# A change to a kernel

A Trainium2 kernel in Tile. Each change is traced through the code before it is run; then its result is given, and at the end why.

## The inputs

From the reference program:

~~~python
D_MODEL = 1024
BATCH = 1
SEQ = 1024
DEPTH = 2
HEAD_DIM = 64
N_HEADS_GDN = D_MODEL // 2 // HEAD_DIM
N_HEADS_RWKV = D_MODEL // 2 // HEAD_DIM
W_GDN = N_HEADS_GDN * HEAD_DIM
W_RWKV = N_HEADS_RWKV * HEAD_DIM
CONV_WIDTH = 4
GDN_CHUNK = 64
RWKV_DECAY_LORA = 64
RWKV_ICLR_LORA = 64
RWKV_GATE_LORA = 128
RWKV_GN_EPS = 64e-5
RWKV_IN = 3 * W_RWKV + RWKV_DECAY_LORA + RWKV_ICLR_LORA + RWKV_GATE_LORA
AB_IN = 4 * W_GDN + 2 * N_HEADS_GDN + RWKV_IN
AB_SPLITS = [3 * W_GDN, 4 * W_GDN, 4 * W_GDN + N_HEADS_GDN, 4 * W_GDN + 2 * N_HEADS_GDN]
RWKV_SPLITS = [W_RWKV, 2 * W_RWKV, 3 * W_RWKV, 3 * W_RWKV + RWKV_DECAY_LORA,
               3 * W_RWKV + RWKV_DECAY_LORA + RWKV_ICLR_LORA]
N_HEADS_RET = 8
RET_KEY_DIM = D_MODEL // N_HEADS_RET
RET_VAL_DIM = 2 * RET_KEY_DIM
W_RET_V = N_HEADS_RET * RET_VAL_DIM
RET_IN = 2 * D_MODEL + 2 * W_RET_V
RET_SPLITS = [D_MODEL, 2 * D_MODEL, 2 * D_MODEL + W_RET_V]
RET_CHUNK = 128
RET_GN_EPS = 1e-6
D_FF = 4 * D_MODEL
~~~

The reference program's inputs, by name, type and shape:

~~~text
x: float32 [1, 1024, 1024]
norm_mix_pre: float32 [2, 1024]
norm_mix_post: float32 [2, 1024]
norm_mlp_pre: float32 [2, 1024]
norm_mlp_post: float32 [2, 1024]
mlp_w_up: float32 [2, 1024, 4096]
mlp_w_down: float32 [2, 4096, 1024]
ab_w_in: float32 [1, 1024, 3856]
gdn_conv_w: float32 [1, 4, 1536]
gdn_a_log: float32 [1, 8]
gdn_dt_bias: float32 [1, 8]
gdn_norm_w: float32 [1, 64]
rwkv_mu: float32 [1, 1792]
rwkv_w0: float32 [1, 512]
rwkv_w2: float32 [1, 64, 512]
rwkv_a0: float32 [1, 512]
rwkv_a2: float32 [1, 64, 512]
rwkv_g2: float32 [1, 128, 512]
rwkv_k_k: float32 [1, 512]
rwkv_k_a: float32 [1, 512]
rwkv_r_k: float32 [1, 8, 64]
rwkv_ln_w: float32 [1, 512]
rwkv_ln_b: float32 [1, 512]
ab_w_out: float32 [1, 1024, 1024]
ret_w_in: float32 [1, 1024, 6144]
ret_gn_w: float32 [1, 2048]
ret_w_out: float32 [1, 2048, 1024]
~~~

## The kernel

This version passes the check below. Parts that the changes do not touch are left out, as marked.

~~~python
import math
from contextlib import ExitStack
from itertools import count
import numpy as np
import concourse.bass as bass
import concourse.tile as tile
from concourse import mybir
from concourse._compat import with_exitstack
F32 = mybir.dt.float32
F32R = mybir.dt.float32r
BF16 = mybir.dt.bfloat16
I32 = mybir.dt.int32
# ... lines 13 to 16 left out
P = 128
D = 1024
T = 1024
KT = D // P
HT = 512
# ... lines 22 to 24 left out
NH_RET = 8
# ... lines 26 to 32 left out
C_SIN = C_COS + T
C_ABV = C_SIN + T
# ... lines 35 to 37 left out
class Region:
    def __init__(self, pool, *spans):
        self.pool, self.open = pool, []
        self.free = [(lo, hi) for a, b in spans for lo, hi in zip(PIECES, PIECES[1:]) if a <= lo and hi <= b]
    def area(self, bufs=1):
        return Area(self, bufs)
    def cut(self, n, dt):
        n = -(-n // 8) * 8
        fits = [o for o in self.open if o[1] == dt and o[0].shape[1] - o[2] >= n]
        if fits:
            o = min(fits, key=lambda o: o[0].shape[1] - o[2])
        else:
            lo, hi = next(f for f in self.free if 256 * (f[1] - f[0]) >= n)
            self.free.remove((lo, hi))
            o = [self.pool.tile([P, 256 * (hi - lo)], dt, tag=f"piece{lo}", name=f"piece{lo}_{next(COUNT)}"), dt, 0]
            self.open.append(o)
        o[2] += n
        return o[0][:, o[2] - n : o[2]]
class Area:
    def __init__(self, region, bufs):
        self.region, self.bufs, self.rings = region, bufs, {}
    def take(self, shape, tag, dt, bufs=None):
        n = int(np.prod(shape[1:]))
        if tag not in self.rings:
            self.rings[tag] = [self.region.cut(n, dt) for _ in range(bufs or self.bufs)]
        ring = self.rings[tag]
        buf = ring.pop(0)
        ring.append(buf)
        v = buf[:, 0:n]
        if len(shape) == 2:
            return v
        names = "abcd"[: len(shape) - 1]
        return v.rearrange(f"p ({' '.join(names)}) -> p {' '.join(names)}", **dict(zip(names, shape[1:])))
class Banks:
    def __init__(self, banks):
        self.banks = list(banks)
    def area(self, bufs):
        return Area(self, bufs)
    def cut(self, n, dt):
        return self.banks.pop(0)
@with_exitstack
def hybrid_block_kernel(
# ... lines 80 to 82 left out
    norms: bass.AP,
    mlp_w_up: bass.AP,
    mlp_w_down: bass.AP,
    ab_w_in: bass.AP,
    ab_w_out: bass.AP,
    ret_w_in: bass.AP,
    ret_w_out: bass.AP,
    vecs: bass.AP,
    gdn_a_log: bass.AP,
    gdn_dt_bias: bass.AP,
    rwkv_w2: bass.AP,
    rwkv_a2: bass.AP,
    rwkv_g2: bass.AP,
    cst: bass.AP,
    out: bass.AP,
):
    nc = tc.nc
    PE, ACT, DVE, POOL, SP = nc.tensor, nc.scalar, nc.vector, nc.gpsimd, nc.sync
    PSUM = bass.MemoryType.PSUM
    uid = [0]
    def mk(pool, shape, tag, dt=F32, **kw):
        if isinstance(pool, Area):
            return pool.take(shape, tag, dt, **kw)
        uid[0] += 1
        return pool.tile(shape, dt, tag=tag, name=f"{tag}_{uid[0]}", **kw)
    glob = ctx.enter_context(tc.tile_pool(name="glob", bufs=1))
    tiny = ctx.enter_context(tc.tile_pool(name="tiny", bufs=4))
    dram = ctx.enter_context(tc.tile_pool(name="dram", bufs=1, space=bass.MemoryType.DRAM))
    sbuf = ctx.enter_context(tc.tile_pool(name="sbuf", bufs=1))
    psum = ctx.enter_context(tc.tile_pool(name="psum", bufs=1, space=PSUM))
    banks = [mk(psum, [P, HT], f"bank{i}") for i in range(8)]
    def region(*spans):
        return Region(sbuf, *spans)
    def bank_area(*ids):
        return Banks([banks[i] for i in ids]).area(len(ids))
    def rows(ap):
        return [ap[t * P : (t + 1) * P, :] for t in range(8)]
    h1, h2, h3 = ([mk(dram, [P, D], f"h{i}_{t}") for t in range(8)] for i in (1, 2, 3))
# ... lines 121 to 126 stand in the diff
    vec = mk(glob, [P, V_N], "vec")
    def value(gen):
        while True:
            try:
                next(gen)
            except StopIteration as e:
                return e.value
    spent = [0.0]
    def mm(ps, lhsT, rhs, start, stop):
        PE.matmul(ps, lhsT, rhs, start=start, stop=stop)
        n = max(256, int(np.prod(rhs.shape[1:])) * (1 if rhs.dtype == F32R else 2))
        spent[0] += n / 2400 * (1 if rhs.dtype == F32R else 2)
    wp = [region((32, 40)).area(2), None]
    def weight_area(a, b):
        wp[1] = region((a, b)).area((b - a) // 8)
    def load_w(src, inner, parts=None, eng=DVE):
        raw = mk(wp[0], [P, D], "wr")
        SP.dma_start(raw.rearrange("p (k c) -> p k c", c=inner), src)
        return split_w(raw, inner, eng, parts)
    def split_w(raw, inner, eng=DVE, parts=None):
        hi = mk(parts or wp[1], [P, D], "wh", F32R)
        lo = mk(parts or wp[1], [P, D], "wl", F32R)
        ACT.copy(hi, raw)
        eng.tensor_tensor(out=lo, in0=raw, in1=hi, op=ALU.subtract)
        return hi.rearrange("p (k c) -> p k c", c=inner), lo.rearrange("p (k c) -> p k c", c=inner)
    def col_tile(w, c0, parts=None, eng=DVE):
        return load_w(w[:, c0 : c0 + P].rearrange("(k p) c -> p k c", p=P), P, parts, eng)
    def proj(ps, w, u):
        wh, wl = w
        for k in range(KT):
            mm(ps, wh[:, k, :], u[0][k], k == 0, False)
            mm(ps, wh[:, k, :], u[1][k], False, False)
            mm(ps, wl[:, k, :], u[0][k], False, k == KT - 1)
    def rsqrt(s, n):
        y = mk(tiny, [P, n], f"rs_y{n}")
        t = mk(tiny, [P, n], f"rs_t{n}")
        DVE.tensor_scalar(out=t.bitcast(I32), in0=s.bitcast(I32), scalar1=1, scalar2=None, op0=ALU.logical_shift_right)
        DVE.tensor_scalar(
            out=y.bitcast(I32), in0=t.bitcast(I32), scalar1=-1.0, scalar2=float(0x5F3759DF), op0=ALU.mult, op1=ALU.add
        )
        for _ in range(3):
            DVE.tensor_tensor(out=t, in0=y, in1=y, op=ALU.mult)
            DVE.scalar_tensor_tensor(out=t, in0=t, scalar=-0.5, in1=s, op0=ALU.mult, op1=ALU.mult)
            DVE.scalar_tensor_tensor(out=y, in0=t, scalar=1.5, in1=y, op0=ALU.add, op1=ALU.mult)
        return y
    def load_row(pool, ap, n, tag, **kw):
        t = mk(pool, [P, n], tag, **kw)
        SP.dma_start(t, ap.partition_broadcast(P))
        return t
    def rms(xt, junk):
        ss = mk(tiny, [P, 1], "ms")
        ACT.activation(junk, xt, AF.Square, accum_out=ss)
        r = mk(tiny, [P, 1], "mr")
        t = mk(tiny, [P, 1], "mt")
        ACT.activation(r, ss, AF.Sqrt, scale=1.0 / D, bias=eps)
        DVE.tensor_scalar(out=ss, in0=ss, scalar1=1.0 / D, scalar2=EPS, op0=ALU.mult, op1=ALU.add)
        DVE.reciprocal(r, r)
        DVE.tensor_tensor(out=t, in0=r, in1=r, op=ALU.mult)
        DVE.scalar_tensor_tensor(out=t, in0=t, scalar=-0.5, in1=ss, op0=ALU.mult, op1=ALU.mult)
        DVE.scalar_tensor_tensor(out=r, in0=t, scalar=1.5, in1=r, op0=ALU.add, op1=ALU.mult)
        return r
    def post_norm(nrm, nu, f, res, dst, t, wb, junk):
        xt = mk(nrm, [P, D], "nx")
        SP.dma_start(xt, res[t])
        u = mk(nu, [P, D], "nu", bufs=1)
        r = rms(f, u) if junk is None else None
        POOL.tensor_tensor(out=u, in0=f, in1=wb, op=ALU.mult)
        r = r or rms(f, junk)
        DVE.scalar_tensor_tensor(out=xt, in0=u, scalar=r, in1=xt, op0=ALU.mult, op1=ALU.add)
        SP.dma_start(dst[t], xt)
        return xt
    def pre_norm(u, xt, wb, psp, sink):
        r = rms(xt, u)
        DVE.scalar_tensor_tensor(out=u, in0=xt, scalar=r, in1=wb, op0=ALU.mult, op1=ALU.mult)
        yield
        for g in range(2):
            ps = mk(psp[0], [P, 4, P], psp[1])
            for j in range(4):
                k = 4 * g + j
                PE.transpose(ps[:, j, :], u[:, k * P : (k + 1) * P], ident)
            sink(g, ps)
    def pair(pool, name):
        return [[mk(pool, [P, 4, HT], f"{name}{n}{g}", F32R) for g in range(2)] for n in "HL"]
    def tiles(u):
        return [[x[k // 4][:, k % 4, :] for k in range(KT)] for x in u]
    def to_pair(u, t):
        tt = slice(t * P, t * P + P)
        def sink(g, ps):
            ACT.copy(u[0][g][:, :, tt], ps)
            DVE.tensor_tensor(out=u[1][g][:, :, tt], in0=ps, in1=u[0][g][:, :, tt], op=ALU.subtract)
        return sink
    def to_dram(stage, tag, t, **kw):
        s = mk(stage, [P, KT, P], tag, **kw)
        def sink(g, ps):
            ACT.copy(s[:, 4 * g : 4 * g + 4, :], ps)
            if g:
                SP.dma_start(ud[t // 4][:, :, t % 4 * P : t % 4 * P + P], s)
        return sink
    def load_u(u, hf):
        for q in range(4):
            raw = mk(wp[0], [P, D], "wr").rearrange("p (k t) -> p k t", k=2)
            SP.dma_start(raw, ud[hf][:, 2 * q : 2 * q + 2, :])
            k = slice(2 * (q % 2), 2 * (q % 2) + 2)
            split_act(u[0][q // 2][:, k, :], u[1][q // 2][:, k, :], raw)
    def split_act(hi, lo, y):
        ACT.copy(hi, y)
        DVE.tensor_tensor(out=lo, in0=y, in1=hi, op=ALU.subtract)
    def bc(ap, n):
        sh = list(ap.shape)
        return ap.unsqueeze(len(sh)).to_broadcast(sh + [n])
    def layer0(meanwhile):
        with ExitStack() as es:
            up = region((0, 32)).area()
# ... lines 240 to 242 left out
            ug = pair(up, "u")
            nrm = region((156, 204)).area(2)
# ... lines 245 to 255 left out
            wb = load_row(nrm, norms[0], D, "wrow", bufs=1)
# ... lines 257 to 266 left out
            def fetch():
                c0 = next(todo, None)
                if c0 is None:
                    return
                raw = mk(wp[0], [P, D], "wr")
                n = 16 if c0 == 2048 else P
                SP.dma_start(
                    raw[:, 0 : KT * n].rearrange("p (k c) -> p k c", c=n),
                    ab_w_in[:, c0 : c0 + n].rearrange("(k p) c -> p k c", p=P),
                )
                ahead.append([c0, raw])
            def ready():
                for a in ahead:
                    if len(a) == 2 and a[0] == 2048:
                        w = mk(wp[1], [P, D], "wh", F32R)[:, 0 : KT * 32].rearrange("p (k c) -> p k c", c=32)
                        raw = a[1][:, 0 : KT * 16].rearrange("p (k c) -> p k c", c=16)
# ... lines 283 to 292 left out
            for t in range(8):
                sink = to_pair(ug, t) if t < 4 else to_dram(nrm, "st", t)
# ... lines 295 to 305 left out
            us = tiles(ug)
# ... lines 307 to 368 left out
            def project(c0, steps):
                a = ahead.pop(0)
                assert a[0] == c0
                wh, wl = a[2]
# ... lines 373 to 385 left out
            def shifted(i, hf, tag, steps, bufs=None):
                ps = yield from project(2064 + P * i, steps)
                xs = mk(fm, [P, HT], tag, bufs=bufs or (4 if tag == "x" else 2))
                mu = vec[:, V_MU + i : V_MU + i + 1]
# ... lines 390 to 426 left out
            def small(hf, r):
# ... lines 428 to 440 left out
                sh = [P, NCH, 8]
# ... lines 442 to 444 left out
                tmp = mk(fm, [P, 5, NCH, 8], "kk", bufs=1)
# ... lines 446 to 486 left out
            def base_inverse(dm, r):
# ... lines 488 to 494 left out
                tmp = mk(pp, [P, 128], "Xt", bufs=1)
# ... lines 496 to 654 left out
            def rwkv_c(p, hf, r):
                par = 0
                S = S_r[p]
# ... lines 658 to 662 left out
                for j in range(NCH):
                    M3 = []
                    for hd in range(2):
                        hr = slice(64 * hd, 64 * hd + 64)
                        sl = slice(j * P, j * P + P)
# ... lines 668 to 675 left out
                    first, final = hf == 0 and j == 0, hf == 1 and j == NCH - 1
# ... lines 677 to 725 left out
                rs = rsqrt(s, 8)
# ... lines 727 to 744 left out
            def gdn_a(p, hf, sm, r):
# ... lines 746 to 802 left out
                def query2():
                    squares(1)
                    rs = rsqrt(ss.rearrange("p a b -> p (a b)"), 16)
# ... lines 806 to 820 left out
                for dst, f in ((MT, kf), (AT, qf)):
                    for hd in range(2):
                        hr = slice(64 * hd, 64 * hd + 64)
                        ps = mk(psb, [P, NCH, P], "ab")
                        for j in range(NCH):
                            sl = slice(j * P, j * P + P)
# ... lines 827 to 839 left out
            def gdn_c(p, hf, r):
                par = 1
                S = S_g[p]
# ... lines 843 to 847 left out
                for j in range(NCH):
                    first, final = hf == 0 and j == 0, hf == 1 and j == NCH - 1
# ... lines 850 to 890 left out
                DVE.tensor_scalar(out=s, in0=s, scalar1=1.0 / 64, scalar2=EPS, op0=ALU.mult, op1=ALU.add)
                rs = rsqrt(s, 8)
                DVE.tensor_tensor(out=rs, in0=rs, in1=cq, op=ALU.mult)
                DVE.tensor_tensor(
                    out=heads(O), in0=heads(O), in1=bc(rs.rearrange("p (j h) -> p j h", h=2), 64), op=ALU.mult
# ... lines 896 to 905 left out
                else:
                    SP.dma_start(yd[hf][p], y)
            sms = [{}, {}]
            last = {}
            def stage_a(kind, p, hf, r):
                if kind == 0 and p == 0:
                    if hf:
                        ug = pair(up, "u")
                        for k in range(KT):
                            raw = mk(fm, [P, HT], "x", bufs=4)
                            SP.dma_start(raw, ud[hf][:, k, :])
                            split_act(ug[0][k // 4][:, k % 4, :], ug[1][k // 4][:, k % 4, :], raw)
                            yield
                        us[:] = tiles(ug)
                    yield from small(hf, sms[hf])
                yield from (gdn_a if kind else rwkv_a)(p, hf, sms[hf], r)
            def stage_b(kind, p, hf, r):
                yield from base_inverse(r["dm"], r)
            def stage_c(kind, p, hf, r):
                yield from (gdn_c if kind else rwkv_c)(p, hf, r)
            def weave(units, stages, waits, keep):
# ... lines 927 to 931 left out
                while live or n < len(units):
                    if free and n < len(units) and n - keep in ended and (n < 2 or "go" in units[n - 2][3]):
                        live.append([now, 0, n, stages[0](*units[n])])
# ... lines 935 to 938 left out
                    _, k, i, gen = t
                    now = max(now, t[0])
                    before = spent[0]
                    wait = next(gen, gen)
                    now += spent[0] - before
                    if wait is not gen:
                        t[0] = now + (waits[k] if wait is None else wait)
# ... lines 946 to 948 left out
                    if k + 1 < len(stages):
                        live.append([max(now, t[0]), k + 1, i, stages[k + 1](*units[i])])
                    else:
                        ended.add(i)
            units = [(kind, p, hf, {}) for hf in range(2) for p in range(4) for kind in range(2)]
            weave(units, (stage_a, stage_b, stage_c), (0.3, 0.5, 3.1), 4)
            order = ((0, 1), (4, 5), (2, 6), (3, 7))
            for hf in range(2):
                yg = pair(up, "u")
                yH, yL = tiles(yg)
                for k in (k for ks in order for k in ks):
                    y = last.get((hf, k))
                    if y is None:
                        y = mk(fm, [P, HT], "x", bufs=4)
                        SP.dma_start(y, yd[hf][k])
                    split_act(yH[k], yL[k], y)
                def weights(ks, c):
                    src = ab_w_out[:, HT * c : HT * c + HT].rearrange("(k p) c -> p k c", p=P)
                    return load_w(src[:, ks[0] : ks[1] + 1 : ks[1] - ks[0]], HT)
                def part(ps, t, ks, w):
                    wh, wl = w
                    tt = slice(t * P, t * P + P)
                    for i, k in enumerate(ks):
                        mm(ps, yH[k][:, tt], wh[:, i, :], k == 0, False)
                        mm(ps, yL[k][:, tt], wh[:, i, :], False, False)
                        mm(ps, yH[k][:, tt], wl[:, i, :], False, k == 7)
                def put(ps, t, c):
                    fs = mk(fm, [P, HT], "x", bufs=4)
                    ACT.copy(fs, ps)
                    SP.dma_start(fd[4 * hf + t][:, HT * c : HT * c + HT], fs)
                for c in range(2):
                    pss = [mk(*((psj, [P, HT], "pj") if t % 2 else (psb, [P, HT], "ab"))) for t in range(4)]
                    if hf and c:
                        weight_area(40, 72)
                        ws = [(ks, weights(ks, c)) for ks in order]
                        meanwhile()
                        for t, ps in enumerate(pss):
                            for ks, w in ws:
                                part(ps, t, ks, w)
                            put(ps, t, c)
                            meanwhile()
                    else:
                        for ks in order:
                            w = weights(ks, c)
                            for t, ps in enumerate(pss):
# ... lines 994 to 1115 stand in the diff
            f = [mk(fp, [P, D], f"rf{t}") for t in range(4)]
            late.extend(f)
            psj, psc, pst = bank_area(4, 5, 6), bank_area(1, 2, 3), bank_area(7, 0)
            us = tiles(ug)
            tabs = {}
            def load_table(c, n, pool=None, off=0):
                tabs[c] = mk(pool or cp, [P, n], f"tab{c}")
                SP.dma_start(tabs[c], cst[:, c + off : c + off + n])
            load_table(C_KD, NH_RET, glob)
            load_table(C_QD, D)
            load_table(C_DEC, D)
            def table(c, i, n):
                return tabs[c][:, i : i + n]
            S = [mk(fp, [P, 256], f"S{h}") for h in range(NH_RET)]
            lg = np.log1p(-np.exp2(-5.0 - np.arange(NH_RET, dtype=np.float32))).astype(np.float32)
            def project(c0):
                w = col_tile(ret_w_in, c0)
                ps = mk(psj, [P, HT], "pj")
                proj(ps, w, us)
                return ps
            def rope(c0, hf, tag):
                ps = project(c0)
                cos, sin = tabs[C_COS], tabs[C_SIN]
                t = mk(tp, [P, HT], "ropet")
                a = mk(tp, [P, HT], tag)
                DVE.tensor_tensor(out=t[0:64], in0=ps[64:128], in1=sin[64:128], op=ALU.mult)
                DVE.tensor_tensor(out=t[64:128], in0=ps[0:64], in1=sin[0:64], op=ALU.mult)
                DVE.tensor_tensor(out=a, in0=ps, in1=cos, op=ALU.mult)
                POOL.tensor_tensor(out=a, in0=a, in1=t, op=ALU.add)
                return a
            def split(pool, shape, tag):
                return mk(pool, shape, tag + "H", F32R), mk(pool, shape, tag + "L", F32R)
            def mm3(ps, a, b, j, start, stop):
                n = j if b[0].shape[1] > 1 else 0
                mm(ps, a[0][:, j, :], b[0][:, n, :], start, False)
                mm(ps, a[1][:, j, :], b[0][:, n, :], False, False)
                mm(ps, a[0][:, j, :], b[1][:, n, :], False, stop)
            def output(h, group, by_token=False):
                def weights(cq):
                    rows_, cols = slice(256 * (h - 1), 256 * (h + 1)), slice(256 * cq, 256 * cq + 256)
                    return load_w(ret_w_out[rows_, cols].rearrange("(k p) c -> p k c", p=P), 256)
                def part(t, cq, w):
                    wh, wl = w
                    tt, cc = slice(t * P, t * P + P), slice(256 * cq, 256 * cq + 256)
                    ps = mk(psj, [P, 256], "pj")
                    for kk in range(4):
                        gH, gL = group[kk // 2]
                        mm(ps, gH[:, kk % 2, tt], wh[:, kk, :], kk == 0, False)
                        mm(ps, gL[:, kk % 2, tt], wh[:, kk, :], False, False)
                        mm(ps, gH[:, kk % 2, tt], wl[:, kk, :], False, kk == 3)
                    if h == 1:
                        ACT.copy(f[t][:, cc], ps)
                    else:
                        DVE.tensor_tensor(out=f[t][:, cc], in0=f[t][:, cc], in1=ps, op=ALU.add)
                if by_token:
                    ws = [weights(cq) for cq in range(4)]
                    for t in range(4):
                        meanwhile()
                        for cq in range(4):
                            part(t, cq, ws[cq])
# ... lines 1176 to 1181 left out
            def normed(nrm, w1, w2, t):
                xt = post_norm(nrm, nrm, f[t], h2, h3, t, w1, None)
                yield
                yield from pre_norm(f[t], xt, w2, (pst, "tr"), to_dram(nrm, "st", t, bufs=2))
            pend, steps = [], []
            def step():
                for gen in steps.pop(0) if steps else ():
                    next(gen, None)
            for hf in range(2):
# ... lines 1191 to 1193 left out
                for h in range(NH_RET):
                    q = rope(P * h, hf, "q")
                    step()
                    while behind:
                        next(behind.pop(0), None)
# ... lines 1199 to 1202 left out
                    while behind:
                        next(behind.pop(), None)
                    qd, t = split(hp, [P, NCH, P], "qd"), mk(tp, [P, NCH, P], "ropet")
                    POOL.tensor_tensor(
# ... lines 1207 to 1209 left out
                    ACT.copy(qd[0], t)
                    POOL.tensor_tensor(out=qd[1], in0=t, in1=qd[0], op=ALU.subtract)
                    pt = mk(pst, [P, NCH, P], "tr")
                    nk = NCH - hf
                    for j in range(nk):
                        PE.transpose(pt[:, j, :], k[:, j * P : (j + 1) * P], ident)
                    kd = split(hp, [P, NCH, P], "kd")
                    ACT.activation(kd[0][:, 0:nk], pt[:, 0:nk], AF.Copy, scale=table(C_KD, h, 1))
                    DVE.scalar_tensor_tensor(
                        out=kd[1][:, 0:nk], in0=pt[:, 0:nk], scalar=table(C_KD, h, 1), in1=kd[0][:, 0:nk],
                        op0=ALU.mult, op1=ALU.subtract,
                    )
                    ws = [load_w(
# ... lines 1223 to 1225 left out
                    for t2 in range(2):
                        ps = mk(psj, [P, 2, 256], "pj")
                        for t1 in range(2):
                            t = 2 * t2 + t1
                            tt = slice(t * P, t * P + P)
                            for kk in range(KT):
                                wh, wl = ws[kk // 4]
# ... lines 1233 to 1245 left out
                    for j in range(NCH):
                        sl = slice(j * P, j * P + P)
# ... lines 1248 to 1255 left out
                    st = mk(tiny, [P, NCH, 2], "st")
                    for j in range(NCH):
                        py = mk(psc, [P, 256], "pc")
                        first, last = hf == 0 and j == 0, hf == 1 and j == NCH - 1
# ... lines 1260 to 1280 left out
                    rs = rsqrt(var, NCH)
# ... lines 1282 to 1310 left out
                if hf == 0:
                    nrm = region((0, 24)).area(1)
                    w1, w2 = (load_row(nrm, norms[4 + i], D, "wrow", bufs=2) for i in (1, 2))
                    run = [normed(nrm, w1, w2, t) for t in range(4)]
                    steps = [[run[i] for i in range(n - 2, n + 1) if 0 <= i < 4] for n in range(6)]
    m = mlp(0, rows(x), h1, h2)
    layer0(lambda: next(m, None))
    ug, behind = value(m)
# ... lines 1319 to 1343 left out
    same = (idx[:, None] // 64) == (idx[None, :] // 64)
# ... lines 1345 to 1364 left out
def _layout(i):
    a = {k: np.asarray(v) for k, v in i.items()}
    norms = np.stack([a[n][layer] for layer in range(2)
# ... lines 1368 to 1370 left out
    parts = [v.reshape(-1, P).T for v in cols]
# ... lines 1372 to 1393 left out
def kernel(**inputs):
# ... lines 1395 to 1399 left out
    for name, a in _layout(inputs).items():
        a = np.ascontiguousarray(a)
        arrays[f"in_{name}_dram"] = a
        args.append(
            nc.dram_tensor(f"in_{name}_dram", a.shape, mybir.dt.from_np(a.dtype), kind="ExternalInput").ap()
        )
    args.append(nc.dram_tensor("out_0_dram", (T, D), F32, kind="ExternalOutput").ap())
# ... lines 1407 to 1410 left out
~~~

## The check

Each version is built for the chip and then run in the instruction-level simulator with its race detector on. The run must end, and the outputs must be finite and agree with the reference within bounds. A version can fail by a data race, a semaphore race, a deadlock, NaN or inf, wrong values, a read of memory that it has not written, or a refusal by the build. The simulator fills memory that was never written with NaN and refuses most reads of bytes that still belong to an earlier tile. Tile gives a tile its slot at its first write; tiles of one tag take their slots in the order in which the code first writes them, while other ready work may be reordered; a deadlock over slots is found when the kernel is built.

## Change 1, to the kernel above

~~~diff
--- before.py
+++ after.py
@@ -121,6 +121,7 @@
     fd = [mk(dram, [P, D], f"fd{t}") for t in range(8)]
     ud = [mk(dram, [P, KT, HT], f"ud{i}") for i in range(2)]
     yd = [[mk(dram, [P, HT], f"yd{hf}{k}") for k in range(KT)] for hf in range(2)]
+    hds = [{(f, t): mk(dram, [P, 4, HT], f"hd{c}{f}{t}") for f in range(2) for t in range(2)} for c in range(4)]
     ident = mk(glob, [P, P], "ident")
     eps = mk(glob, [P, 1], "eps")
     POOL.memset(eps, EPS)
@@ -994,122 +995,299 @@
                                 part(ps, t, ks, w)
                         for t, ps in enumerate(pss):
                             put(ps, t, c)
+    def split_in(area, shape, src, tag, eng=DVE):
+        hi, lo = mk(area, shape, tag + "H", F32R), mk(area, shape, tag + "L", F32R)
+        ACT.copy(hi, src)
+        eng.tensor_tensor(out=lo, in0=src, in1=hi, op=ALU.subtract)
+        return hi, lo
+    def post_norm_in(nrm, f, res, dst, t, wb, junk):
+        xt = mk(nrm, [P, D], "nx")
+        SP.dma_start(xt, res[t])
+        r = rms(f, junk)
+        POOL.tensor_tensor(out=f, in0=f, in1=wb, op=ALU.mult)
+        DVE.scalar_tensor_tensor(out=xt, in0=f, scalar=r, in1=xt, op0=ALU.mult, op1=ALU.add)
+        SP.dma_start(dst[t], xt)
+        return xt
     def mlp(layer, res, mid, dst, late=()):
         if True:
-            hp = region((0, 32)).area(4)
+            bs = [region((a, a + 16)).area() for a in (140, 156)]
+            b11, b21 = ([mk(a, [P, 4, HT], f"b{i}", F32R) for i in "HL"] for a in bs)
             if layer:
-                up = [region((140, 172)).area(), region((104, 136)).area()]
-                nrm, nrm2 = region((40, 64)).area(2), region((88, 104)).area(3)
-                begin = region((64, 72)).area()
+                wrow, nrm, tmp = region((24, 32)).area(2), region((32, 40)).area(2), region((172, 180)).area()
+                nfa = None
+                at = dict(t1=104, t2=120, t3=40, b22=56, t4=88)
+                ring, keep = region((180, 204)).area(6), region((16, 24)).area(2)
+                late_r = region((72, 80)).area(4)
             else:
-                up = [region((140, 172)).area(), region((172, 196), (128, 136)).area()]
-                nrm, nrm2 = region((104, 128)).area(2), region((72, 88)).area(3)
-                begin = region((88, 96)).area()
-            fp, tp = region((72, 104)).area(), region((136, 140)).area(2)
-            psu, psd, pst = bank_area(4, 5, 6, 0), bank_area(1, 2, 3), bank_area(7, 0)
+                wrow, nrm, tmp = region((32, 40)).area(2), region((180, 188)).area(2), region((24, 32)).area()
+                nfa = region((172, 180)).area(2)
+                at = dict(t1=104, t2=120, t3=188, b22=72, t4=88)
+                ring, keep = region((40, 72)).area(8), region((16, 24)).area(2)
+                late_r = region((172, 180)).area(4)
+            raws = region((0, 16)).area(2)
+            tp = region((136, 140)).area(1)
             psx = bank_area(7, 6, 5, 4)
-            ug = [pair(up[i], f"mu{i}") for i in range(2)]
-            us = [tiles(u) for u in ug]
-            wrow = nrm if layer else region((196, 204)).area(2)
+            psn = bank_area(3, 2)
+            ug = [[b11[i], b21[i]] for i in range(2)]
+            ops = {"b11": b11, "b21": b21}
+            if layer:
+                load_u(ug, 0)
             w1 = load_row(wrow, norms[4 * layer + 1], D, "wrow")
             w2 = load_row(wrow, norms[4 * layer + 2], D, "wrow")
+            def combine(t):
+                tt = slice(t % 4 * P, t % 4 * P + P)
+                sh = [P, 4, P]
+                ts = {}
+                def put(n, src, eng):
+                    hi, lo = (x[:, :, tt] for x in ops[n])
+                    ACT.copy(hi, src)
+                    eng.tensor_tensor(out=lo, in0=src, in1=hi, op=ALU.subtract)
+                def sink(g, ps):
+                    if "t1" not in ops:
+                        for n, a in at.items():
+                            area = region((a, a + 16)).area()
+                            ops[n] = [mk(area, [P, 4, HT], f"{n}{i}", F32R) for i in "HL"]
+                    if g == 0:
+                        ts["b12"] = mk(tp, sh, "b12")
+                        ts["t1"] = mk(tmp, sh, "t1")
+                        ACT.copy(ts["b12"], ps)
+                        DVE.tensor_tensor(out=ts["t1"], in0=ps, in1=b11[0][:, :, tt], op=ALU.subtract)
+                        DVE.tensor_tensor(out=ts["t1"], in0=ts["t1"], in1=b11[1][:, :, tt], op=ALU.subtract)
+                        put("t1", ts["t1"], DVE)
+                        return
+                    for n in ("t2", "t3", "t4"):
+                        ts[n] = mk(tmp, sh, n)
+                    DVE.tensor_tensor(out=ts["t2"], in0=ps, in1=ts["t1"], op=ALU.subtract)
+                    DVE.tensor_tensor(out=ts["t3"], in0=ps, in1=ts["b12"], op=ALU.subtract)
+                    put("b22", ps, DVE)
+                    put("t2", ts["t2"], DVE)
+                    POOL.tensor_tensor(out=ts["t4"], in0=b21[0][:, :, tt], in1=ts["t2"], op=ALU.subtract)
+                    put("t3", ts["t3"], POOL)
+                    POOL.tensor_tensor(out=ts["t4"], in0=ts["t4"], in1=b21[1][:, :, tt], op=ALU.add)
+                    put("t4", ts["t4"], POOL)
+                return sink
             def normed(t):
                 if layer:
                     f = late[t - 4]
                 else:
-                    f = mk(nrm, [P, D], "nf")
+                    f = mk(nfa, [P, D], "nf")
                     SP.dma_start(f, fd[t])
-                junk = mk(tp, [P, HT], "relu").bitcast(BF16)
-                xt = post_norm(nrm, nrm2 if layer else nrm, f, res, mid, t, w1, junk)
-                yield
-                yield from pre_norm(
-                    mk(nrm2, [P, D], "nv"), xt, w2, (psx if t < 4 else psd, "pd"), to_pair(ug[t // 4], t % 4)
-                )
-            first = {0: col_tile(mlp_w_up[layer], 0, begin, POOL)}
+                junk = mk(tp, [P, HT], "junk").bitcast(BF16)
+                xt = post_norm_in(nrm, f, res, mid, t, w1, junk)
+                yield
+                yield from pre_norm(f, xt, w2, (psx if t < 4 else psn, "pd"),
+                                    to_pair(ug, t) if t < 4 else combine(t))
             run = [normed(t) for t in range(8)]
             if layer:
-                load_u(ug[0], 0)
-                steps = ((), (4,), (5, 4), (6, 5, 4), (7, 6, 5))
+                steps = ((), (4,), (5, 4), (6, 5), (7, 6))
             else:
-                steps = ((0, 1, 0, 2, 1, 3, 2), (0, 3), (1,), (2,), (3,))
+                steps = ((0, 1, 0, 0, 2, 1), (1, 3, 2), (2, 4, 3), (3, 5), (4, 5))
             for ts in steps:
                 for t in ts:
                     next(run[t], None)
                 yield
+            def quads(p):
+                raw = mk(raws, [P, KT, 2 * P], "raw")
+                SP.dma_start(raw, mlp_w_up[layer][:, 2 * P * p : 2 * P * (p + 1)].rearrange("(k p) c -> p k c", p=P))
+                return {f"a{f + 1}{k + 1}": raw[:, 4 * k : 4 * k + 4, P * f : P * f + P] for f in range(2) for k in range(2)}
+            def operand(src, eng=DVE):
+                return split_in(ring, [P, 4, P], src, "op", eng)
+            def product(ps, w, u, start, stop):
+                for k in range(4):
+                    PE.matmul(ps, w[0][:, k, :], u[0][:, k, :], start=start and k == 0, stop=False, skip_group_check=True)
+                    PE.matmul(ps, w[0][:, k, :], u[1][:, k, :], start=False, stop=False, skip_group_check=True)
+                    PE.matmul(ps, w[1][:, k, :], u[0][:, k, :], start=False, stop=stop and k == 3, skip_group_check=True)
+            psu = bank_area(0, 1, 4, 5, 6, 7, 2, 3)
+            hd = hds
+            def store(p, f, t, r):
+                POOL.tensor_tensor(out=r, in0=r, in1=r, op=ALU.mult)
+                SP.dma_start(hd[p // 4][f, t][:, p % 4, :], r)
+            def first_part(p, q, w11, w12, rs):
+                b1 = mk(psu, [P, HT], "pu")
+                product(b1, w11, b11, True, False)
+                x1 = mk(keep, [P, HT], "x1")
+                ACT.copy(x1, b1)
+                return b1, x1
+            def second_part(p, b1, w12, rs):
+                product(b1, w12, b21, False, True)
+                r = mk(rs, [P, HT], "r")
+                ACT.activation(r, b1, AF.Relu)
+                store(p, 0, 0, r)
+            begun = []
+            for p in range(2):
+                q = quads(p)
+                begun.append((q, operand(q["a11"]), operand(q["a12"])))
             if layer == 0:
-                weight_area(40, 72)
-            def upward(*tiles, between=()):
-                between = iter(between)
-                ws = [first.pop(i, None) or col_tile(mlp_w_up[layer], P * i, None, POOL if i < 4 else DVE) for i in tiles]
-                hs = [(mk(hp, [P, T], "hH", F32R), mk(hp, [P, T], "hL", F32R)) for i in tiles]
-                for hf in range(2):
-                    sl = slice(HT * hf, HT * hf + HT)
-                    for w, (hH, hL) in zip(ws, hs):
-                        ps = mk(psu, [P, HT], "pu")
-                        proj(ps, w, us[hf])
-                        r = mk(tp, [P, HT], "relu")
-                        ACT.activation(r, ps, AF.Relu)
-                        ACT.activation(hH[:, sl], r, AF.Square)
-                        DVE.tensor_tensor(out=r, in0=r, in1=r, op=ALU.mult)
-                        DVE.tensor_tensor(out=hL[:, sl], in0=r, in1=hH[:, sl], op=ALU.subtract)
-                        for t in next(between, ()):
-                            next(run[t], None)
-                return hs
-            def downward(i0, hs, after=None):
-                ws = [load_w(mlp_w_down[layer, P * (i0 + n) : P * (i0 + n + 1), :].rearrange("p (k c) -> p k c", k=2), 512)
-                      for n in range(len(hs))]
-                for t in range(8):
-                    tt = slice(t * P, t * P + P)
-                    for c in range(2):
-                        ps = mk(psd, [P, HT], "pd")
-                        for n, ((hH, hL), (wh, wl)) in enumerate(zip(hs, ws)):
-                            mm(ps, hH[:, tt], wh[:, c, :], n == 0, False)
-                            mm(ps, hL[:, tt], wh[:, c, :], False, False)
-                            mm(ps, hH[:, tt], wl[:, c, :], False, n == len(hs) - 1)
-                        dstf = facc[t][:, HT * c : HT * c + HT]
-                        if i0 == 0:
-                            ACT.copy(dstf, ps)
+                for t in (4, 6, 5, 7, 6, 6, 7, 7):
+                    next(run[t], None)
+            else:
+                for t in (7, 6, 5, 4, 7, 6, 5, 7, 6, 7):
+                    next(run[t], None)
+            parts = [first_part(p, begun[p][0], begun[p][1], begun[p][2], keep) for p in range(2)]
+            for p in range(2):
+                second_part(p, parts[p][0], begun[p][2], keep)
+            sums = region((24, 32)).area()
+            us_ = region((32, 40)).area(2)
+            for p in range(16):
+                if p < 2:
+                    q = begun[p][0]
+                    b1, x1 = parts[p]
+                else:
+                    q = quads(p)
+                    b1, x1 = first_part(p, q, operand(q["a11"]), None, late_r)
+                S = mk(sums, [P, 4, 4, P], "S")
+                POOL.tensor_tensor(out=S[:, 0], in0=q["a21"], in1=q["a22"], op=ALU.add)
+                POOL.tensor_tensor(out=S[:, 1], in0=S[:, 0], in1=q["a11"], op=ALU.subtract)
+                POOL.tensor_tensor(out=S[:, 2], in0=q["a11"], in1=q["a21"], op=ALU.subtract)
+                POOL.tensor_tensor(out=S[:, 3], in0=q["a12"], in1=S[:, 1], op=ALU.subtract)
+                b6 = mk(psu, [P, HT], "pu")
+                product(b6, operand(S[:, 1]), ops["t2"], True, True)
+                u2 = mk(us_, [P, HT], "u2")
+                DVE.tensor_tensor(out=u2, in0=x1, in1=b6, op=ALU.add)
+                b7 = mk(psu, [P, HT], "pu")
+                product(b7, operand(S[:, 2]), ops["t3"], True, False)
+                u3 = mk(us_, [P, HT], "u3")
+                DVE.tensor_tensor(out=u3, in0=u2, in1=b7, op=ALU.add)
+                b5 = mk(psu, [P, HT], "pu")
+                product(b5, operand(S[:, 0]), ops["t1"], True, False)
+                r22 = mk(late_r, [P, HT], "r")
+                DVE.tensor_tensor(out=r22, in0=u3, in1=b5, op=ALU.add)
+                ACT.activation(r22, r22, AF.Relu)
+                store(p, 1, 1, r22)
+                if p >= 2:
+                    second_part(p, b1, operand(q["a12"]), late_r)
+                product(b7, operand(q["a22"]), ops["t4"], False, True)
+                r21 = mk(late_r, [P, HT], "r")
+                DVE.tensor_tensor(out=r21, in0=u2, in1=b7, op=ALU.add)
+                ACT.activation(r21, r21, AF.Relu)
+                store(p, 1, 0, r21)
+                product(b5, operand(S[:, 3]), ops["b22"], False, True)
+                r12 = mk(late_r, [P, HT], "r")
+                DVE.tensor_tensor(out=r12, in0=u2, in1=b5, op=ALU.add)
+                ACT.activation(r12, r12, AF.Relu)
+                store(p, 0, 1, r12)
+            place = dict(a11=140, a21=148, b22=0, b12=8, a12=164, b11=156, a22=172, b21=180)
+            raw = {n: mk(region((a, a + 8)).area(), [P, 4, HT], n) for n, a in place.items()}
+            def fetch(c, *names):
+                for n in names:
+                    i, j = int(n[1]) - 1, int(n[2]) - 1
+                    for s in range(2):
+                        if n[0] == "a":
+                            src = hd[c][j, i][:, 2 * s : 2 * s + 2, :]
                         else:
-                            DVE.tensor_tensor(out=dstf, in0=dstf, in1=ps, op=ALU.add)
-                    if after is not None:
-                        after(t)
-            if layer == 0:
-                for t in (4, 5, 4):
-                    next(run[t])
-                steps = ((6, 5, 4), (7, 6, 5), (7, 6), (7,))
-            else:
-                steps = ((7, 6), (7,))
-            hs = upward(0, 1, 2, 3, between=steps)
+                            r0 = 2 * P * (4 * c + 2 * s)
+                            src = mlp_w_down[layer][r0 : r0 + 4 * P, HT * j : HT * j + HT].rearrange(
+                                "(q f p) d -> f p q d", f=2, p=P)[i]
+                        SP.dma_start(raw[n][:, 2 * s : 2 * s + 2, :], src)
+            fetch(0, "a11", "a21", "b22", "b12", "b11", "a22", "a12", "b21")
+            half = region((24, 32)).area(1)
+            ring = region((104, 136), (40, 56)).area(3)
+            fp = region((72, 104)).area()
             facc = [mk(fp, [P, D], f"fa{t}") for t in range(8)]
-            downward(0, hs[:2])
-            prev = (2, hs[2:])
-            for g in range(2, 15):
-                hs = upward(2 * g) + upward(2 * g + 1)
-                downward(*prev)
-                prev = (2 * g, hs)
-            prev[1].extend(upward(30) + upward(31))
-            ug = pair(region((140, 172)).area(), "u") if layer == 0 else None
-            nrm = region((40, 72) if layer else (104, 136)).area(2)
-            w1 = load_row(nrm, norms[4 * layer + 3], D, "wrow")
-            if layer == 0:
-                w2 = load_row(nrm, norms[4], D, "wrow")
-            def finish(t):
-                junk = mk(tp, [P, HT], "relu").bitcast(BF16)
-                xt = post_norm(nrm, nrm, facc[t], mid, dst, t, w1, junk)
-                yield
-                if layer == 0:
-                    sink = to_pair(ug, t) if t < 4 else to_dram(nrm, "st", t, bufs=1)
-                    yield from pre_norm(mk(nrm, [P, D], "nv"), xt, w2, (pst, "tr"), sink)
-            run = [finish(t) for t in range(8)]
-            def after(t):
+            single = {n: mk(region((a, a + 8)).area(), [P, 4, HT], f"acc{n}") for n, a in ((7, 16), (6, 56), (1, 64))}
+            acc = {
+                **{n: [x[:, t, :] for t in range(4)] for n, x in single.items()},
+                2: [facc[t][:, 0:HT] for t in range(4)], 3: [facc[t][:, HT:D] for t in range(4)],
+                4: [facc[t + 4][:, 0:HT] for t in range(4)], 5: [facc[t + 4][:, HT:D] for t in range(4)],
+            }
+            psd = bank_area(0, 1, 2, 3, 4, 5, 6, 7)
+            sh = [P, 2, HT]
+            def plus(eng, out, a, b, op=ALU.add):
+                eng.tensor_tensor(out=out, in0=a, in1=b, op=op)
+            def prepare(n, s, v):
+                v = {k: x[:, 2 * s : 2 * s + 2, :] for k, x in raw.items()}
+                if n == 7:
+                    a, b = mk(half, sh, "s3"), mk(half, sh, "t3")
+                    plus(POOL, a, v["a11"], v["a21"], ALU.subtract)
+                    plus(POOL, b, v["b22"], v["b12"], ALU.subtract)
+                elif n == 5:
+                    a, b = v["a21"], v["b12"]
+                    plus(POOL, a, a, v["a22"])
+                    plus(POOL, b, b, v["b11"], ALU.subtract)
+                elif n == 6:
+                    a, b = v["a21"], v["b12"]
+                    plus(POOL, a, a, v["a11"], ALU.subtract)
+                    plus(POOL, b, v["b22"], b, ALU.subtract)
+                elif n == 3:
+                    a, b = v["a12"], v["b22"]
+                    plus(POOL, a, a, v["a21"], ALU.subtract)
+                elif n == 4:
+                    a, b = v["a22"], v["b12"]
+                    plus(POOL, b, b, v["b21"], ALU.subtract)
+                else:
+                    a, b = (v["a11"], v["b11"]) if n == 1 else (v["a12"], v["b21"])
+                return split_in(ring, sh, a, "a"), split_in(ring, sh, b, "b")
+            def flush(n, c, t, ps):
+                a = acc[n][t]
+                if c == 0:
+                    ACT.copy(a, ps)
+                elif c == 3 and n == 4:
+                    plus(DVE, a, a, ps, ALU.subtract)
+                else:
+                    plus(DVE, a, a, ps)
+            def combined(n):
+                for t in range(4):
+                    v = {k: x[t] for k, x in acc.items()}
+                    if n == 7:
+                        plus(POOL, v[4], v[7], v[4], ALU.subtract)
+                    elif n == 1:
+                        plus(POOL, v[2], v[2], v[1])
+                    elif n == 5:
+                        plus(POOL, v[3], v[3], v[5])
+                        plus(POOL, v[5], v[5], v[7])
+                    elif n == 6:
+                        plus(DVE, v[1], v[1], v[6])
+                        plus(DVE, v[3], v[3], v[1])
+                        plus(DVE, v[4], v[4], v[1])
+                        plus(POOL, v[5], v[5], v[1])
+            frees = {5: ("b11",), 6: ("a11",), 3: ("a21", "b22", "a12"), 4: ("b12", "a22", "b21")}
+            order = (7, 1, 5, 6, 2, 3, 4)
+            run = []
+            def end(t):
                 for i in range(t, max(t - 3, -1), -1):
                     next(run[i], None)
-            downward(*prev, after)
-            return ug, [run[i] for i in (7, 6, 7)]
+            for c in range(4):
+                for n in order:
+                    pss = [mk(psd, [P, HT], "pd") for _ in range(4)]
+                    lastn = c == 3 and n in (3, 4)
+                    for s in range(2):
+                        a, b = prepare(n, s, raw)
+                        if c == 3 and n == 3 and s:
+                            ugn = pair(region((140, 172)).area(), "u") if layer == 0 else None
+                            nrm, rowa = region((16, 24)).area(2), region((0, 8)).area(2)
+                            stp, jk = region((24, 32)).area(2), region((136, 140)).area(1)
+                            w1 = load_row(rowa, norms[4 * layer + 3], D, "wrow")
+                            if layer == 0:
+                                w2 = load_row(rowa, norms[4], D, "wrow")
+                            pst = bank_area(0, 1, 2, 3)
+                            def finish(t):
+                                junk = mk(jk, [P, HT], "junk").bitcast(BF16)
+                                xt = post_norm_in(nrm, facc[t], mid, dst, t, w1, junk)
+                                yield
+                                if layer == 0:
+                                    sink = to_pair(ugn, t) if t < 4 else to_dram(stp, "st", t, bufs=2)
+                                    yield from pre_norm(facc[t], xt, w2, (pst, "tr"), sink)
+                            run.extend(finish(t) for t in range(8))
+                        if s and n in frees and c < 3:
+                            fetch(c + 1, *frees[n])
+                        for t in range(4):
+                            tt = slice(t * P, t * P + P)
+                            for q in range(2):
+                                PE.matmul(pss[t], a[0][:, q, tt], b[0][:, q, :], start=s == 0 and q == 0, stop=False)
+                                PE.matmul(pss[t], a[1][:, q, tt], b[0][:, q, :], start=False, stop=False)
+                                PE.matmul(pss[t], a[0][:, q, tt], b[1][:, q, :], start=False, stop=s == 1 and q == 1)
+                            if s:
+                                flush(n, c, t, pss[t])
+                                if lastn:
+                                    end(t + (4 if n == 4 else 0))
+                    if c == 3:
+                        combined(n)
+            return ugn, [run[i] for i in (7, 6, 7)]
     def layer1(ug, behind, late, meanwhile):
         if True:
             rest, early = region((72, 136)), region((40, 72))
             yp, Yp, sp = region((0, 24)).area(3), region((24, 32)).area(2), region((136, 140)).area(1)
+            wp[0] = region((32, 40)).area(2)
             weight_area(172, 204)
             cp, tp = early.area(1), early.area(2)
             fp, hp = rest.area(1), rest.area(2)
~~~

### Trace

1. The diff, hunk by hunk.
 - Line 124: `hds`, sixteen DRAM tiles `hd{c}{f}{t}` of [P,4,HT].
 - `split_in` and `post_norm_in`: the latter multiplies `f` in place on POOL.
 - `mlp` front: new areas; `b11`, `b21` in 140..172; `combine` builds t1, t2, t3, t4, b22; banks 7,6,5,4 and 3,2.
 - `mlp` upward: `quads`, `product`, `psu` over eight banks, results squared and stored to `hds`.
 - `mlp` downward: `place`, `fetch`, `prepare`, `flush`, `combined`, `finish`.
 - `layer1`: a fresh `wp[0]` in (32,40).

2. Upward algebra. With C = A·B, the code takes S1=a21+a22, S2=S1−a11, S3=a11−a21, S4=a12−S2, t1=b12−b11, t2=b22−t1, t3=b22−b12. Does the sign of t4 fit? `in0=b21[0], in1=ts["t2"], op=ALU.subtract`, then `+b21[1]`, gives b21−t2, the negative of the usual T4. The C21 line adds: `product(b7, operand(q["a22"]), ops["t4"], False, True)` and `u2+b7`, so P1+P6+P7−P4 results. r22 = u2+P7+P5, r12 = u2+P5+P3, r11 = P1+P2. All four blocks are right.

3. Upward storage and indices. `a{f+1}{k+1}` takes k tiles 4k..4k+3 and columns P*f of the 256 columns of p. The result goes to `hd[p // 4][f, t][:, p % 4, :]`, feature 256p+128f+partition. Downward, rows start at 256(4c+2s), and `"(q f p) d -> f p q d"` with `[i]` picks parity i and q = 0,1. That matches `hd[c][j, i][:, 2*s:2*s+2, :]`, so both contraction operands name the same features.

4. Upward banks. `psu` cycles 0,1,4,5,6,7,2,3. The first two b1 take 0 and 1; p=0 takes 4,5,6; p=1 takes 7,2,3; p=2 takes 0,1,4,5; p=3 takes 6,7,2,3; p=15 again 6,7,2,3. Each bank is reused after its last reader in program order. b1, b7 and b5 are read halfway through a group and then continued without `start`. The PSUM page of the Trainium skill allows a synchronised read of a partial sum and says a matmul without the first flag adds where the bit is set. No other start hits the bank in between, so the sums continue correctly.

5. Upward rings. Layer 0 `ring` (40,72): 8 × (2+2) KiB = 32 KiB. Layer 1 `ring` (180,204): 6 × 4 = 24 KiB. `begun` holds four operand pairs live; no further pair is taken before `second_part` has used them. `raws` 2 × 8 = 16 KiB; p=2 refills p=0's slot after p=0's last use. `S` is 8 KiB in (24,32); `us_` 2 × (2+2) = 8; `keep` x1 2×2 plus r 2×2 = 8. `tmp` has four tags of 2 KiB; `tp` has junk and b12, 4 KiB. All fit.

6. Layer 0 norm schedule, rings of two. Step one `(0,1,0,0,2,1)`: xt0 A, xt1 B, tile 0 finishes, xt2 A. Then tile 1 finishes before xt3 takes B, tile 2 before tile 4's `nf` and xt take A, tile 3 before 5. After the layer, `(4,6,5,7,6,6,7,7)` finishes 4 before 6 loads A, and 5 before 7 loads B. Is fd[4] written in time? `run[4]` starts at the third `meanwhile`, after `put` of t=1; fd[4] came with t=0. No sink of t≥4 runs inside layer 0, so `tmp` at (24,32) is untouched while `yg` in (0,32) is live.

7. Does `wrow` at (32,40) take the slot from the raw weights too early? `ws = [(ks, weights(ks, c)) for ks in order]` precedes the first `meanwhile()`, and no later weight load is printed there. In layer 1, `load_u` goes through `wp[0]` at the first `meanwhile`; `nrm` in (32,40) is first written at the second. The four token weights are loaded before both. Closed.

8. Layer 1's `wrow` sits in (24,32), the place of `Yp`, while the last output matmuls still read `group`. `group` elements are [P,2,HT] high and low, 8 KiB per head, which is what `yp = region((0, 24)).area(3)` holds for three heads; `Yp` has room for two 4 KiB blocks. The defining lines are left out. The sizes place `group` in `yp`, so no reader of `Yp` appears after that write.

9. Layer 1's lazily made tiles sit at 104, 120, 40, 56, 88. They appear at the first sink, after layer 1 ended. Tile 7 still needs `late[3]`; the old code put live norm buffers at 88..104 and 40..64, consistent with `rf` at 72..88. `late_r` (72,80) is first written after all sinks.

10. Downward order 7,1,5,6,2,3,4. 7 reads a11,a21,b22,b12 unmodified; 1 reads a11,b11; 5 makes a21=S1 and b12=T1; 6 makes S2 and T2; 2 reads a12,b21; 3 makes a12=S4; 4 makes b12=T2−b21. Refetch: b11 after 5, a11 after 6, a21,b22,a12 after 3, b12,a22,b21 after 4. Each comes after `prepare` with s=1, its last reader. No refetched block is needed in its old form.

11. Accumulators: c=0 copies into every one, so no unwritten read. At c=3: v4 = P7−P4(c0..2); v2 += P1; v3 += P5; v5 += P7; v1 = P1+P6; v3, v4, v5 each += v1. Then 2 and 3 add their last parts and `c == 3 and n == 4` subtracts. C11, C12 are complete after 3, C21, C22 after 4, where `end` begins them. Sound.

12. Does the tail transpose into an open bank? Product number 3·7+5 = 26 is even, so n=3 uses banks 0..3, and `pst` is 0,1,2,3. Tile 0's transposes run at `end(2)`, in banks 0 and 1, flushed at t=0 and 1. Tile 1's run at `end(3)`, in 2 and 3, after t=3 was flushed. n=4 is number 27, banks 4..7. No open sum is cleared.

13. Tail slots, created after `prepare(3, 1)`: `rowa` (0,8) over b22, `ugn` 140..172 over a11,a21,b11,a12, `nrm` (16,24) over accumulator 7, whose last read is `combined(5)`, `stp` (24,32) over `half`. n=4 reads 8..16, 172, 180, none overlapped. `behind` keeps facc[6], facc[7], w2, xt and `stp` into layer 1. Before it drains, the printed layer 1 writes only (32,40), (40,72), 172..204 and constants, so no slot cycle forms there.

14. `wp[0]` had its piece retaken by `wrow` and `us_`; the new `wp[0] = region((32, 40)).area(2)` gives layer 1 a fresh tile. Without it the old tile would be used; the line closes it.

15. The list `PIECES` is left out. New spans need edges such as 8, 16, 56, 148, 164, 180, 188. Eight-KiB cuts with one of 4 at 136 satisfy every old and new span; nothing printed contradicts that. POOL operands are all SBUF, PSUM is read only by ACT and DVE, and F32R outputs on POOL already occur.

16. No fault found. The riskiest access is the tail transpose into banks 0..3 during n=3, closed by `range(t, max(t - 3, -1), -1)`, which delays tile 0's transposes until t=2. Residual doubt lies in `PIECES`, the unprinted `Yp` use and numerical bounds. The forecast is a pass.

Verdict before the run: it passes the check (chance of passing: 82 in 100).

### Result

The version passed the check. It also gave the right result on a Trainium2 chip.

## Why change 1 passed

A near version deadlocked:

~~~text
DeadlockException: Deadlock detected!
Tile piece180_75_10110 (needed by I-10125, InstDMACopy from kernel.py::1180) is waiting for a slot of tag 'piece180' of pool 'sbuf' (bufs=1); all of that tag's slots are held by piece180_45_7684.
Tile piece40_88_10143 (needed by I-10207, InstTensorCopy from kernel.py::1000) is waiting for a slot of tag 'piece40' of pool 'sbuf' (bufs=1); all of that tag's slots are held by piece40_58_7995.
Tile piece140_38_7674 (needed by I-7808, InstTensorTensor from kernel.py::217) is waiting for a slot of tag 'piece140' of pool 'sbuf' (bufs=1); all of that tag's slots are held by piece140_37_7673.
[cut]
~~~

From that version to this one (the hunks that bear on the fault; 4 others are left out):

~~~diff
--- before.py
+++ after.py
@@ -1011,6 +1011,6 @@
     def mlp(layer, res, mid, dst, late=()):
         if True:
-            b11, b21 = ([mk(region((a, a + 16)).area(), [P, 4, HT], f"b{n}{i}", F32R) for i in "HL"]
-                        for a, n in ((140, 11), (156, 21)))
+            bs = [region((a, a + 16)).area() for a in (140, 156)]
+            b11, b21 = ([mk(a, [P, 4, HT], f"b{i}", F32R) for i in "HL"] for a in bs)
             if layer:
                 wrow, nrm, tmp = region((24, 32)).area(2), region((32, 40)).area(2), region((172, 180)).area()
@@ -1038,7 +1038,4 @@
                 tt = slice(t % 4 * P, t % 4 * P + P)
                 sh = [P, 4, P]
-                if "t1" not in ops:
-                    for n, a in at.items():
-                        ops[n] = [mk(region((a, a + 16)).area(), [P, 4, HT], f"{n}{i}", F32R) for i in "HL"]
                 ts = {}
                 def put(n, src, eng):
@@ -1047,4 +1044,8 @@
                     eng.tensor_tensor(out=lo, in0=src, in1=hi, op=ALU.subtract)
                 def sink(g, ps):
+                    if "t1" not in ops:
+                        for n, a in at.items():
+                            area = region((a, a + 16)).area()
+                            ops[n] = [mk(area, [P, 4, HT], f"{n}{i}", F32R) for i in "HL"]
                     if g == 0:
                         ts["b12"] = mk(tp, sh, "b12")
~~~

The easiest place to break was the split of one span into a high and a low tile. `Region.cut` makes a tile with `tag=f"piece{lo}"` from the first free piece. Every fresh `Region` starts with all its pieces free.

The near version wrote `mk(region((a, a + 16)).area(), ...)` inside the loop over `"HL"`. Each half therefore got a new region and took the same first piece. For `b11` that is `piece140`, with one buffer.

The message shows it: `piece140_38_7674` waits, at a tensor-tensor, for the slot held by `piece140_37_7673`. That tensor-tensor is likely the subtract in `to_pair`, which writes the low half and reads the high half. The high tile cannot be released before its reader runs, and the reader cannot run without the low tile's slot. The rule comes from the code, the stated one-slot pool and the message.

The waits on `piece180` and `piece40` are likely consequences.

In this version `bs = [region((a, a + 16)).area() for a in (140, 156)]` makes one area per span. Its `Region.cut` removes the first piece, so the second tag takes the next one, and each 8 KiB half has its own slot. `area = region((a, a + 16)).area()` does the same for the tiles of `at`. The near version had the same flaw there, which the printed message does not show.

The trace in hindsight. The forecast was right, with a gap. The near version's real risk, two halves cut from two fresh regions over one span, was never tested: step 1 only notes "`b11`, `b21` in 140..172" and step 5 only checks the sizes and reuse of other areas. Steps 12 and 13 closed the tail well; recounted, product 26 from zero uses banks 0 to 3. Steps 8, 9 and 15 rested on left-out lines (`group`, the `rf` pieces, `PIECES`), and step 13 on the unprinted part of layer 1. The pass settles the `PIECES`, `Yp` and numerical doubts for this build, and the chip run also gave the right result.

To carry over. When tiles are cut from a helper that starts each region with every piece free, check that tiles cut from one span and live together come from one region object. Two fresh regions over one span give both the same one-slot tag, and an instruction that reads one and first writes the other deadlocks.
